# A change to a kernel

A Trainium2 kernel in Tile. Each change is traced through the code before it is run; then its result is given, and at the end why.

## The inputs

From the reference program:

~~~python
D_MODEL = 1024
BATCH = 1
SEQ = 1024
DEPTH = 2
N_A_LAYERS = DEPTH // 2
N_B_LAYERS = DEPTH - N_A_LAYERS
RET_HEADS = 4
RET_QK_DIM = 256
RET_V_DIM = 512
RET_WIDTH = RET_HEADS * RET_V_DIM
RET_QK_WIDTH = RET_HEADS * RET_QK_DIM
RET_CHUNK = 128
ROPE_BASE = 10000.0
SB_HEADS = 8
SB_QK_DIM = 128
SB_V_DIM = 256
SB_QK_WIDTH = SB_HEADS * SB_QK_DIM
SB_WIDTH = SB_HEADS * SB_V_DIM
SB_BLOCK = 128
EPS = 1e-6
kernel_name = "yoco_retention_stickbreaking_hybrid"
_drawn_inputs = setup_inputs
def setup_inputs(seed: int = 0) -> dict:
    key = jax.random.key(seed)
    ks = jax.random.split(key, 12)
    d = D_MODEL
    ret_in_cols = 2 * RET_QK_WIDTH + 2 * RET_WIDTH
    sb_in_cols = SB_QK_WIDTH + SB_WIDTH
    kv_cols = SB_QK_WIDTH + SB_WIDTH
    def gain(k, shape):
        return 1.0 + 0.02 * jax.random.normal(k, shape, jnp.float32)
    def dense(k, shape, fan_in):
        return jax.random.normal(k, shape, jnp.float32) * (fan_in ** -0.5)
    return {
        "x": jax.random.normal(ks[0], (BATCH, SEQ, d), jnp.float32),
        "ret_norm_pre": gain(ks[1], (N_A_LAYERS, d)),
        "ret_w_in": dense(ks[2], (N_A_LAYERS, d, ret_in_cols), d),
        "ret_w_out": dense(ks[3], (N_A_LAYERS, RET_WIDTH, d), RET_WIDTH),
        "ret_norm_post": gain(ks[4], (N_A_LAYERS, d)),
        "kv_norm": gain(ks[5], (d,)),
        "w_kv": dense(ks[6], (d, kv_cols), d),
        "sb_norm_pre": gain(ks[7], (N_B_LAYERS, d)),
        "sb_w_in": dense(ks[8], (N_B_LAYERS, d, sb_in_cols), d),
        "sb_w_out": dense(ks[9], (N_B_LAYERS, SB_WIDTH, d), SB_WIDTH),
        "sb_norm_post": gain(ks[10], (N_B_LAYERS, d)),
    }
def setup_inputs(seed=0):
    import zlib
    import numpy as np
    out = dict(_drawn_inputs(seed))
    spreads = {}
    factors = {'ret_norm_post': 3.309, 'kv_norm': 4.223, 'sb_norm_pre': 4.375, 'sb_norm_post': 5.052}
    for name, (base, spread) in spreads.items():
        noise = np.random.default_rng([zlib.crc32(name.encode()), seed]).standard_normal(out[name].shape)
        drawn = base * np.exp(spread * noise) if base else spread * noise
        out[name] = __import__('jax').numpy.asarray(drawn.astype(out[name].dtype))
    for name, factor in factors.items():
        out[name] = (out[name] * factor).astype(out[name].dtype)
    return out
~~~

## The kernel

This version passes the check below. Parts that the changes do not touch are left out, as marked.

~~~python
import math
from contextlib import ExitStack
import numpy as np
import concourse.bass as bass
import concourse.tile as tile
from concourse import mybir
from concourse._compat import with_exitstack
F32 = mybir.dt.float32
F32R = mybir.dt.float32r
AF = mybir.ActivationFunctionType
ALU = mybir.AluOpType
D = 1024
SEQ = 1024
HT = 512
NH = 4
QK = 256
VD = 512
NPAIR = 4
EPS = 1e-6
GAMMA = [math.exp(math.log1p(-(2.0 ** (-5.0 - h)))) for h in range(NH)]
SKEW = 2
LEAD = 2
QSCALE = 1.0 / math.sqrt(128.0)
G_PRE, G_POST, G_KV, G_SB, G_SBPOST = range(5)
@with_exitstack
def trunk(ctx, tc, xT, wts, gains, trig, ident_in, cols, out):
    nc = tc.nc
    sb = ctx.enter_context(tc.tile_pool(name="sb", bufs=1))
    ps = ctx.enter_context(tc.tile_pool(name="ps", bufs=1, space=bass.MemoryType.PSUM))
    dr = ctx.enter_context(tc.tile_pool(name="dr", bufs=1, space=bass.MemoryType.DRAM))
    BUFS = dict(xh=8, tab=2, wraw=6, whl=3, S=2, qk=1, v=4, vo=4, oT=1, A=5, sgn=2, AT=3,
                ko=2, sg=4, f2=6, acc=2, small=24, col=8, sc0=1, sc1=1, sc2=1, sc3=1, ma=2, mb=2, z=2, o=2)
    cnt = [0]
    def S(tag, shape, dt=F32):
        cnt[0] += 1
        return sb.tile([128] + list(shape), dt, tag=tag, name=f"{tag}{cnt[0]}", bufs=BUFS[tag])
    def PS(tag):
        cnt[0] += 1
        return ps.tile([128, 512], F32, tag=tag, name=f"p{tag}{cnt[0]}", bufs=BUFS[tag])
    def DRAM(name, dt):
        return dr.tile([128, 1024], dt, tag=name, name=name)
    def hl(tag):
        return S(tag, [2, 512], F32R)
    def f32(ap):
        return ap.bitcast(F32)
    def dma(dst, src, eng=nc.sync):
        eng.dma_start(dst.bitcast(F32), src.bitcast(F32))
    keep = tc.keep_in_program_order
    V, A_, G, MM = nc.vector, nc.scalar, nc.gpsimd, nc.tensor.matmul
    gn = sb.tile([128, 48], F32, name="gn")
    dma(gn[:, 0:40], gains)
    cc = sb.tile([128, 32], F32, name="cc")
    mhalf = sb.tile([128, 8], F32, name="mhalf")
    V.memset(mhalf[:], -0.5)
    warm = sb.tile([128, 8], F32, name="warm")
    A_.activation(warm[:], mhalf[:], AF.Sigmoid)
    ident = sb.tile([128, 128], F32, name="ident")
    identr = sb.tile([128, 128], F32R, name="identr")
    onesr = sb.tile([128, 128], F32R, name="onesr")
    ones = sb.tile([128, 128], F32, name="ones")
    V.memset(ones[:], 1.0)
    banks4 = ("ma", "ma", "mb", "mb")
    def late_constants():
        dma(ident[:], ident_in)
        dma(cc[:], cols)
        V.tensor_copy(identr[:], ident[:])
        V.tensor_copy(onesr[:], ones[:])
    def gcol(which, c):
        return gn[:, which * 8 + c:which * 8 + c + 1]
    def unit(idx, gain=None):
        w = S("whl", [2, 1024], F32R)
        for c in range(2):
            o = 512 * c
            raw = S("wraw", [512])
            dma(raw[:], wts[idx, :, o:o + 512])
            for a, b, g in [(p[0] - o, p[1] - o, p[2]) for p in gain if o <= p[0] < o + 512] if gain else [(0, 512, None)]:
                split((w[:, 0, o + a:o + b], w[:, 1, o + a:o + b]), raw[:, a:b], g)
        return w
    def mm3(p, lh, ll, rh, rl, start, stop, goes_on=False):
        kw = dict(skip_group_check=True) if goes_on else {}
        MM(p, lh, rh, start=start, stop=False, **kw)
        MM(p, lh, rl, start=False, stop=False, **kw)
        MM(p, ll, rh, start=False, stop=stop, **kw)
    class Chunks(list):
        def __init__(self, chunks, pre=None):
            super().__init__(chunks)
            self.pre = pre
        def __getitem__(self, i):
            x = super().__getitem__(i)
            return Chunks(x, None if i.start else self.pre) if isinstance(i, slice) else x
        def __add__(self, other):
            turn = self[-2]
            def both():
                other.pre()
                turn()
            return Chunks(list(self)[:-2] + [both, self[-1]] + list(other), self.pre)
    def ahead(n, make):
        box = {}
        def get(u):
            if u < n and u not in box:
                box[u] = make(u)
            return box.get(u)
        return get
    def proj(base, xh, typ, evac, gain=None):
        box = {}
        get = ahead(4, lambda kk: unit(base + kk, gain(kk) if gain else None))
        def chunk(j):
            kk, half, c = j // 4, j // 2 % 2, j % 2
            i = 2 * kk + c
            if j == 0:
                box["b"] = [PS(n) for n in banks4]
            w, x, banks = get(kk), xh[i], box["b"]
            if j % 4 == LEAD:
                get(kk + 1)
            for b in (2 * half, 2 * half + 1):
                bl = slice(128 * b, 128 * b + 128)
                if typ == "N":
                    n = slice(512 * c + 128 * b, 512 * c + 128 * b + 128)
                    mm3(banks[b][:], w[:, 0, n], w[:, 1, n], x[:, 0, :], x[:, 1, :], i == 0, i == 7)
                else:
                    n = slice(512 * c, 512 * c + 512)
                    mm3(banks[b][:], x[:, 0, bl], x[:, 1, bl], w[:, 0, n], w[:, 1, n], i == 0, i == 7)
            if j >= 12 and c:
                evac(2 * half, banks)
        return Chunks([lambda j=j: chunk(j) for j in range(16)], lambda: get(0))
    def outproj(base, oT, y_d, first, acc=None, tags=None):
        box = {}
        get = ahead(4, lambda ng: unit(base + ng))
        def sum_so_far(c):
            y = S("f2", [512])
            if not first:
                dma(y[:], y_d[c])
            return y
        sums = ahead(8, sum_so_far)
        def chunk(j):
            c, half = divmod(j, 2)
            ng, b = divmod(c, 2)
            w = get(ng)
            if j % 4 == LEAD:
                get(ng + 1)
            if half == 0:
                box["p"] = PS(tags[c % 4] if tags and c < 4 else banks4[c % 4])
                sums(c)
                if not first:
                    sums(c + 1)
                    sums(c + 2)
            p, y = box["p"], sums(c)
            for e in (2 * half, 2 * half + 1):
                n = slice(256 * e + 128 * b, 256 * e + 128 * b + 128)
                mm3(p[:], w[:, 0, n], w[:, 1, n], oT()[e][:, 0, :], oT()[e][:, 1, :], e == 0, e == 3)
            if half == 0:
                return
            if first:
                A_.activation(y[:], p[:], AF.Copy)
            else:
                V.tensor_tensor(y[:], p[:], y[:], ALU.add)
            dma(y_d[c], y[:])
            if acc is not None:
                sumsq(acc, y[:], c)
        return Chunks([lambda j=j: chunk(j) for j in range(16)], lambda: get(0))
    def merge(main, *sides, nxt=None):
        done = [0] * len(sides)
        for i, m in enumerate(main):
            if nxt and nxt.pre and i == len(main) - 2:
                nxt.pre()
            m()
            for k, (steps, lead, tail) in enumerate(sides):
                n = len(main) - lead - tail
                upto = min(len(steps), len(steps) * max(0, i + 1 - lead) // n)
                while done[k] < upto:
                    steps[done[k]]()
                    done[k] += 1
    def sumsq(acc, src, c):
        if c == 0:
            acc.append(S("acc", [512]))
            A_.activation(acc[0][:], src, AF.Square)
        else:
            t = S("f2", [512])
            A_.activation(t[:], src, AF.Square)
            G.tensor_tensor(acc[0][:], acc[0][:], t[:], ALU.add)
    def rstd_col(acc):
        p = PS("z")
        for b in range(4):
            MM(p[:, b:b + 1], acc[:, 128 * b:128 * b + 128], ones[:, 0:1], start=True, stop=True)
        ms = S("small", [4])
        V.tensor_scalar(ms[:], p[:, 0:4], 1.0 / D, EPS, ALU.mult, ALU.add)
        col = S("col", [4])
        G.tensor_tensor(col[:], ms[:], mhalf[:, 0:4], ALU.pow)
        return col
    def diag(col):
        d = hl("sgn")
        for b in range(4):
            n = slice(128 * b, 128 * b + 128)
            V.tensor_scalar(d[:, 0, n], ident[:], col[:, b:b + 1], None, ALU.mult)
            V.scalar_tensor_tensor(d[:, 1, n], ident[:], col[:, b:b + 1], f32(d[:, 0, n]), ALU.mult, ALU.subtract)
        return d
    def keep_row(d):
        p = PS("z")
        for l in range(2):
            MM(p[:], onesr[:], d[:, l, :], start=l == 0, stop=l == 1)
        row = S("acc", [512])
        A_.activation(row[:], p[:], AF.Copy)
        return row
    def split(dst, src, scale=None):
        if scale is None:
            A_.activation(dst[0], src, AF.Copy)
            V.tensor_tensor(dst[1], src, f32(dst[0]), ALU.subtract)
        else:
            A_.activation(dst[0], src, AF.Copy, scale=scale)
            V.scalar_tensor_tensor(dst[1], src, scale, f32(dst[0]), ALU.mult, ALU.subtract)
    def flat(x):
        return x[:, :, :].rearrange("p a b -> p (a b)")
    st_d = [[DRAM(f"st{h}{d}", F32R) for d in range(2)] for h in range(NH)]
    y_d = [[dr.tile([128, 512], F32, tag=f"y{t}{c}", name=f"y{t}{c}") for c in range(8)] for t in range(2)]
    h_d = [[DRAM(f"h{t}{c}", F32) for c in range(4)] for t in range(2)]
    k_d = [DRAM(f"k{h}", F32R) for h in range(8)]
    v_d = [[DRAM(f"v{p}{b}", F32R) for b in range(4)] for p in range(NPAIR)]
    class Ctx:
        pass
    xp = xT.rearrange("(c k p) t -> k p c t", c=2, k=4, p=128)
    def a_load(t, i, tag):
        raw = S(tag, [1024])
        dma(raw[:].rearrange("p (c t) -> p c t", c=2), xp[i][:, :, HT * t:HT * t + HT])
        return raw
    def a_prep(t):
        X = Ctx()
        X.xh, X.T, X.raw = [None] * 8, [None] * 4, [None] * 4
        X.cos, X.sin = S("tab", [512]), S("tab", [512])
        def tables():
            dma(X.cos[:], trig[0, :, HT * t:HT * t + HT])
            dma(X.sin[:], trig[1, :, HT * t:HT * t + HT])
        tags = ["A"] * 5 + ["AT"] * 3
        def norm(k):
            i, c = k % 4, k // 4
            if t and c == 0:
                X.raw[i] = a_load(t, i, "S")
                if i == 3:
                    tables()
            src = X.raw[i][:, 512 * c:512 * c + 512]
            V.scalar_tensor_tensor(src, src, gcol(G_PRE, k), X.row[:], ALU.mult, ALU.mult)
            x = X.xh[k] = hl("xh")
            split((x[:, 0, :], x[:, 1, :]), src)
        def sums(i):
            raw = X.raw[i]
            q = [raw[:, 256 * n:256 * n + 256] for n in range(4)]
            X.T[i] = []
            a, b = S("f2", [2, 256]), S("f2", [2, 256])
            V.tensor_tensor(a[:, 0], q[0], q[1], ALU.subtract)
            V.tensor_tensor(a[:, 1], q[2], a[:, 0], ALU.subtract)
            V.tensor_tensor(b[:, 0], q[2], q[0], ALU.subtract)
            V.tensor_tensor(b[:, 1], q[3], a[:, 1], ALU.subtract)
            for f in (a, b):
                x = S(tags.pop(0), [2, 2, 256], F32R)
                split((x[:, :, 0, :], x[:, :, 1, :]), f[:])
                X.T[i] += [x[:, 0], x[:, 1]]
        if t:
            return X, [f for i in range(4) for f in (lambda i=i: norm(i), lambda i=i: norm(4 + i), lambda i=i: sums(i))]
        first = Ctx()
        first.xh = [None] * 8
        def load(k):
            i, c = k % 4, k // 4
# ... lines 262 to 265 left out
            if k == 0:
                first.o = S("oT", [4, 2, 512], F32R)
            if k == 4:
                first.o = S("qk", [4, 2, 512], F32R)
            x = first.xh[k] = first.o[:, k % 4]
            split((x[:, 0, :], x[:, 1, :]), src, gcol(G_PRE, k))
            if k == 0:
                first.acc = S("acc", [512])
                A_.activation(first.acc[:], src, AF.Square)
            else:
                f = S("f2", [512])
                A_.activation(f[:], src, AF.Square)
                V.tensor_tensor(first.acc[:], first.acc[:], f[:], ALU.add)
        def stat1():
            tables()
            first.col = rstd_col(first.acc)
        def stat2():
            first.d = diag(first.col)
        def stat3():
            X.row = keep_row(first.d)
        return X, first, [lambda k=k: load(k) for k in range(8)], \
            [stat1, stat2, stat3] + [lambda k=k: norm(k) for k in range(8)], [lambda i=i: sums(i) for i in range(4)]
    def a_stats(t):
        box = {}
        def sq(i):
            for k in (2 * i - 2, 2 * i - 1):
                if k < 0:
                    continue
                raw = box[k]
                if k == 0:
                    box["acc"] = S("acc", [512])
                    A_.activation(box["acc"][:], raw[:], AF.Square)
                else:
                    A_.activation(raw[:], raw[:], AF.Square)
                    G.tensor_tensor(box["acc"][:], box["acc"][:], raw[:], ALU.add)
            for k in (2 * i, 2 * i + 1):
                if k < 8:
                    raw = box[k] = S("sg", [512])
                    dma(raw[:], xT[128 * k:128 * k + 128, HT * t:HT * t + HT])
        def col():
            box["col"] = rstd_col(box["acc"])
        def dia():
            box["d"] = diag(box["col"])
        def row():
            rowh[0] = keep_row(box["d"])
# ... lines 311 to 321 left out
    class AHead:
        def __init__(self, t, h, X):
            self.t, self.h, self.X, self.base = t, h, X, 16 * h
        def qk(self):
# ... lines 326 to 335 left out
        def vput(self, tb, src, c):
            x = self.v[tb] = hl("v")
            split((x[:, 0, :], x[:, 1, :]), src, c)
        def gput(self, tb, src):
            g = self.sg[tb] = S("sg", [512])
            A_.activation(g[:], src, AF.Sigmoid)
            V.tensor_tensor(g[:], src, g[:], ALU.mult)
        def first_v(self, X):
            self.v = [None] * 4
            def evac(n, bv):
                vc = S("small", [4])
                V.tensor_tensor(vc[:], X.col[:], cc[:, 4 * self.h:4 * self.h + 4], ALU.mult)
                for b in (n, n + 1):
                    self.vput(b, bv[b][:], vc[:, b:b + 1])
            return proj(self.base + 4, X.xh, "V", evac)
        def first_g(self):
            self.sg = [None] * 4
            def evac(n, bg):
                for b in (n, n + 1):
                    self.gput(b, bg[b][:])
            return proj(self.base + 8, self.X.xh, "V", evac)
        def vg(self):
            X, base, h = self.X, self.base, self.h
            self.v, self.sg = [None] * 4, [None] * 4
            box = {"S": [None, None]}
            def left(n, i):
                w = S("whl", [2, 1024], F32R)
                if n == 5:
# ... lines 364 to 366 left out
                    def load(which, kk):
                        raw = S("wraw", [512])
                        dma(raw[:], wts[base + 4 + 4 * which + kk, :, cl])
                        return raw[:]
# ... lines 371 to 390 left out
                return w
            def right(n, kt, tb):
                tl = slice(128 * tb, 128 * tb + 128)
                if n in (1, 2, 3):
                    x, o = X.xh[kt + (0 if n == 1 else 4)], 0 if n == 3 else 256
                    return [x[:, l, o + 128 * tb:o + 128 * tb + 128] for l in range(2)]
                return [X.T[kt][{5: 0, 6: 1, 7: 2, 4: 3}[n]][:, l, tl] for l in range(2)]
            def copy(p):
                c = S("f2", [512])
                A_.activation(c[:], p[:], AF.Copy)
                return c
            def plus(c, p):
                V.tensor_tensor(c[:], p[:], c[:], ALU.add)
                return c[:]
# ... lines 405 to 438 left out
            return Chunks([lambda n=n, i=i, kk=kk: chunk(n, i, kk) for n, i in order for kk in range(2)], lambda: get(0))
        def out(self, y_d, acc=None, tags=None):
            return outproj(self.base + 12, lambda: self.oT, y_d, self.h == 0, acc, tags)
        def scores(self):
# ... lines 443 to 481 left out
            def state_in():
                for d in range(2):
                    s = hl("ko")
                    dma(flat(s), st_d[h][d][:])
                    self.state.append(s)
# ... lines 487 to 508 left out
            def normed():
                ib, p, r, nb = late.pop(0)
                if ib % 2 == 0:
                    self.on2 = S("sgn", [1024])
                on = self.on2[:, 512 * (ib % 2):512 * (ib % 2) + 512]
                A_.activation(on, p[:], AF.Identity, scale=r[:], bias=nb[:])
                self.on.append(on)
# ... lines 516 to 521 left out
        def begin(self):
            steps = self.mix()
            self.left = steps[self.nmix:]
            return steps[:self.nmix]
        def rest(self):
            return self.left if self.nmix else self.mix()
        def tail(self):
            return self.rest() + self.gate(), 1, 4
        def gate(self):
            o = S("qk" if self.h == NH - 1 else "oT", [4, 2, 512], F32R)
            self.oT = [o[:, e] for e in range(4)]
            def step(ib):
                on = self.on[ib]
                V.tensor_tensor(on, on, self.sg[ib][:], ALU.mult)
                pt = PS("z")
                il = slice(128 * ib, 128 * ib + 128)
                for e in range(4):
                    nc.tensor.transpose(pt[:, 128 * e:128 * e + 128], on[:, 128 * e:128 * e + 128], ident[:])
                split((o[:, :, 0, il], o[:, :, 1, il]), pt[:].rearrange("p (e n) -> p e n", e=4))
            return [lambda ib=ib: step(ib) for ib in range(4)]
    def a_post(t, y_d, acc):
        box = {}
        def stat1():
            box["col"] = rstd_col(acc[0])
        def stat2():
            box["d"] = diag(box["col"])
        def row():
            box["rows"] = keep_row(box["d"])
            box["acc"] = S("acc", [512])
        def load(k):
            y, raw = box[k] = pair(k) if t else (S("vo", [512]), S("vo", [512]))
            dma(y[:], y_d[k])
            dma(raw[:], xT[128 * k:128 * k + 128, HT * t:HT * t + HT])
        def add(k):
            c2, c = divmod(k, 2)
            y, raw = box[k]
            V.scalar_tensor_tensor(y[:], y[:], gcol(G_POST, k), box["rows"][:], ALU.mult, ALU.mult)
            (V if t else G).tensor_tensor(y[:], y[:], raw[:], ALU.add)
            dma(h_d[t][c2][:, 512 * c:512 * c + 512], y[:])
        def square(k):
            y, raw = box[k]
            if k == 0:
                A_.activation(box["acc"][:], y[:], AF.Square)
            else:
                A_.activation(raw[:], y[:], AF.Square)
                G.tensor_tensor(box["acc"][:], box["acc"][:], raw[:], ALU.add)
        def stat3():
            colh[t] = rstd_col(box["acc"])
        return [stat1, stat2, row] + in_turn(8, 3 if t else 0, load, add, square) + [stat3]
    def in_turn(n, lead, load, add, square=None):
        def step(k):
            if k == 0:
                for i in range(lead):
# ... lines 575 to 583 left out
    def pair(k):
        if k % 3 == 2:
            return S("tab", [512]), S("tab", [512])
        x = S("S", [2, 512])
        return x[:, 0], x[:, 1]
    def c_prep(t):
        X = Ctx()
        X.xh = [None] * 8
        box = {}
        def load(k):
            c2, c = divmod(k, 2)
            if c == 0:
                raw = box["raw"] = S("A", [2, 512])
                dma(flat(raw), h_d[t][c2][:])
                V.tensor_tensor(raw[:], raw[:], rowh[0][:].unsqueeze(1).broadcast_to([128, 2, 512]), ALU.mult)
            x = X.xh[k] = hl("xh")
            split((x[:, 0, :], x[:, 1, :]), box["raw"][:, c])
        return X, [lambda k=k: load(k) for k in range(8)]
    def c_stats(t):
        box = {}
        def dia():
            box["d"] = diag(colh[t])
        def row():
            rowh[0] = keep_row(box["d"])
        return [dia, row]
    def gkq(kk):
        return [(512 * c + 256 * s, 512 * c + 256 * s + 256, gcol((G_KV, G_SB)[s], 2 * kk + c))
                for c in range(2) for s in range(2)]
    def gone(which):
        return lambda kk: [(512 * c, 512 * c + 512, gcol(which, 2 * kk + c)) for c in range(2)]
    class CPair:
        def __init__(self, t, pr, X):
            self.t, self.pr, self.X, self.base, self.off = t, pr, X, 64 + 16 * pr, HT * t
            self.oT = [None] * 4
            self.A = [[], []]
# ... lines 619 to 632 left out
            def evac(n, bv):
                for b in (n, n + 1):
                    x = S("v", [2, 2, 256], F32R)
                    pv = bv[b][:].rearrange("p (h e) -> p h e", h=2)
                    split((x[:, :, 0, :], x[:, :, 1, :]), pv)
                    self.v.append(x)
                    if self.t == 0:
                        dma(v_d[self.pr][b][:], x[:].rearrange("p h l e -> p (h l e)"))
            return proj(self.base + 4, self.X.xh, "V", evac, gone(G_KV))
        def gproj(self):
            self.sg = []
            def evac(n, bg):
                for b in (n, n + 1):
                    g = S("sg", [512])
                    A_.activation(g[:], bg[b][:], AF.Sigmoid)
                    V.tensor_tensor(g[:], bg[b][:], g[:], ALU.mult)
                    self.sg.append(g)
            return proj(self.base + 8, self.X.xh, "N", evac, gone(G_SB))
        def out(self, y_d, acc=None):
            return outproj(self.base + 12, lambda: self.oT, y_d, self.pr == 0, acc)
        def rows(self, hh):
            box = {}
            def row(tb, part):
# ... lines 656 to 660 left out
                W = off + w
# ... lines 662 to 678 left out
        def tail(self):
            self.gate0()
            st, gate = self.mix(1)
            return st + [gate], 3, 1
        def mix(self, hh):
# ... lines 684 to 686 left out
            box = {}
            def turn(i):
                own, s = blocks[i]
                t0 = s if own else 0
# ... lines 691 to 703 left out
            def mul(i):
# ... lines 705 to 709 left out
                for e in range(2):
                    el = slice(128 * e, 128 * e + 128)
                    mm3(box["po"][e][:, tl], vh[:, el], vl[:, el], at[i][:, 0, tl], at[i][:, 1, tl], i == 0, i == nb - 1)
            def step(i):
                if i < nb:
                    turn(i)
                if i >= SKEW:
                    mul(i - SKEW)
# ... lines 718 to 725 left out
            return [lambda i=i: step(i) for i in range(nb + SKEW)], gate
    def c_post(t, y_d, acc):
        box = {}
        def stat1():
            box["col"] = rstd_col(acc[0])
        def stat2():
            box["d"] = diag(box["col"])
        def row():
            box["rows"] = keep_row(box["d"])
        def load(k):
            c2, c = divmod(k, 2)
            y, raw = box[k] = pair(k)
            dma(y[:], y_d[k])
            dma(raw[:], h_d[t][c2][:, 512 * c:512 * c + 512])
        def add(k):
            y, raw = box[k]
            V.scalar_tensor_tensor(y[:], y[:], gcol(G_SBPOST, k), box["rows"][:], ALU.mult, ALU.mult)
            V.tensor_tensor(y[:], y[:], raw[:], ALU.add)
            dma(out[128 * k:128 * k + 128, HT * t:HT * t + HT], y[:])
        return [stat1, stat2, row] + in_turn(8, 2, load, add)
    def finish(t, P, y_d):
        w = [[None, None] for _ in range(4)]
        hs, y, acc, box = [], [], S("acc", [512]), {}
# ... lines 749 to 757 left out
        def fetch():
            f = S("oT", [8, 512])
            for c in range(8):
                dma(f[:, c], y_d[c])
                y.append(f[:, c])
# ... lines 763 to 788 left out
        def row(th):
            box["row"] = PS("z")
            MM(box["row"][:, :256], ones[:], box["d"][:, :256], start=True, stop=True)
        def write(th, k):
            tl = slice(256 * th, 256 * th + 256)
            h = hs[k // 2][:, 512 * (k % 2) + 256 * th:512 * (k % 2) + 256 * th + 256]
            V.scalar_tensor_tensor(y[k][:, tl], y[k][:, tl], gcol(G_SBPOST, k), box["row"][:, :256], ALU.mult, ALU.mult)
            (G if th == 0 or k in (0, 2, 4) else V).tensor_tensor(y[k][:, tl], y[k][:, tl], h, ALU.add)
            dma(out[128 * k:128 * k + 128, HT * t + 256 * th:HT * t + 256 * th + 256], y[k][:, tl])
        def post(th):
            return [lambda: col(th), lambda: row(th)] + [lambda k=k: write(th, k) for k in range(8)]
# ... lines 800 to 802 left out
    def run():
        phases = [("A", 0), ("A", 1), ("C", 0), ("C", 1)]
        X, first, load, norm, sums = a_prep(0)
        post, pend = [], []
        def go(main, sides=None):
            if pend:
                m, s = pend.pop()
                merge(m, *(s() if s else []), nxt=main)
            if main is not None:
                pend.append((main, sides))
        for ip, (kind, t) in enumerate(phases):
            yd, last = y_d[ip % 2], None
            nxt = phases[ip + 1] if ip + 1 < len(phases) else None
            n0, n1, n2 = 4, 5, 2
            post3 = [post[:n0], post[n0:n0 + n1], post[n0 + n1:n0 + n1 + n2], post[n0 + n1 + n2:]]
# ... lines 818 to 820 left out
            for u in range(4):
                if kind == "A":
                    H = AHead(t, u, X)
                    if u == 0 and ip == 0:
                        main = H.first_v(first)
                        load[0]()
                        for k in range(8):
# ... lines 828 to 833 left out
                            if k > 2:
                                norm[k - 3]()
                        go(H.qk(), lambda: [(norm[5:], 0, 4)])
                        go(H.first_g(), lambda H=H: [(H.scores(), 6, 0), (sums, 0, 6)])
                        H.nmix = 0
                        last = H
                        continue
                    elif u == 0:
                        go(H.qk())
                    else:
                        n = 7 if ip == 0 and u == 1 else 8
                        go(H.qk(), lambda L=last, n=n: [(L.rest(), 0, n), (L.gate(), 18 - n, 2)])
                        held = last.out(yd, None, None if u < 3 else ("ma",) * 4)
                        go(held if u < 3 else held[:4],
                           lambda H=H, L=last, u=u, side=(pre if u == 2 and nxt[0] == "A" else post[:5] if u == 1 else post[7:10] if u == 2 else pre, 0, 2 if u < 3 else 0):
                           [(L.give, 0, 12 if u < 3 else 0), side, (H.scores(), 5, 1) if u < 3 else ([], 0, 0)])
                        held = held[4:]
                    H.nmix = 3 if t else 2
                    go(H.vg(), lambda H=H, u=u, more=post[5:7] if u == 1 else post[10:] if u == 2 else []:
                       [([], 0, 0) if 0 < u < 3 else (H.scores(), 3, 15), (H.begin(), 20, 0), (more, 4, 8)])
                    last = H
                else:
                    P = CPair(t, u, X)
                    if u == 0:
                        go(P.kqproj())
                        go(P.vproj(), lambda P=P: [(P.rows(0), 2, 0), (post3[0], 5, 0)])
                    else:
                        def ends(L=last, more=post3[2] if u == 1 else []):
                            L.gate0()
                            st, gate = L.mix(1)
                            return [(st + [gate], 6, 2), (more, 0, 4)]
                        go(P.kqproj(), ends)
                        held = last.out(yd)
                        if u < 3:
                            go(held + P.vproj(), lambda P=P, more=(post3[3], 4, 0) if u == 1 else (pre, 8, 8): [(P.rows(0), 4, 8), more])
                        else:
                            go(P.vproj(), lambda P=P: [(P.rows(0), 4, 4)])
                    def weigh(P=P, u=u):
                        st, gate = P.mix(0)
                        P.gate0 = gate
                        return [(st + P.rows(1), 5 if u == 0 else 0, 0), (post3[1] if u == 0 else [], 2, 0)]
                    go(P.gproj(), weigh)
                    last = P
            acc = []
            if nxt:
                go(held, lambda L=last: [L.tail(), (load[:n], 0, 0)])
                X, load = (a_prep if nxt[0] == "A" else c_prep)(nxt[1])
                X.row = rowh[0]
                n = len(load) // 2
                go(last.out(yd, acc), lambda L=last, load=load, n=n: [(L.give if kind == "A" else [], 0, 12), (load[n:], 0, 4)])
                post = (a_post if kind == "A" else c_post)(t, yd, acc)
            else:
                go(None)
                prep, fetch, (first, second), post = finish(t, last, yd)
                merge(held, last.tail(), (prep, 0, 0))
                fetch()
                merge(first)
                merge(second, (post(0), 1, 1))
                for s in post(1):
                    s()
    with tc.manual_schedule(engines={mybir.EngineType.DVE}):
        run()
def _shape_constants():
    half = QK // 2
    inv = (np.float32(1.0) / (np.float32(10000.0) ** (np.arange(half, dtype=np.float32) / np.float32(half)))).astype(np.float32)
    ang = (np.arange(SEQ, dtype=np.float32)[None, :] * inv[:, None]).astype(np.float32)
    trig = np.stack([np.cos(ang.astype(np.float64)), np.sin(ang.astype(np.float64))]).astype(np.float32)
    cols = np.zeros((128, 32), np.float64)
    p = np.arange(128, dtype=np.float64)
    for h in range(NH):
        for b in range(4):
            lg = math.log1p(-(2.0 ** (-5.0 - h)))
            t = 128 * b + p
            cols[:, 4 * h + b] = np.exp(-lg * t)
            cols[:, 16 + 4 * h + b] = EPS * 256.0 * np.exp(-2.0 * lg * t)
    return trig, np.eye(128, dtype=np.float32), cols.astype(np.float32)
def _in_units(w):
    return w.reshape(4, 2, 128, 512).transpose(0, 2, 1, 3).reshape(4, 128, 1024)
def _out_units(w):
    return w.reshape(4, 128, 4, 256).transpose(2, 1, 0, 3).reshape(4, 128, 1024)
def kernel(x, ret_norm_pre, ret_w_in, ret_w_out, ret_norm_post, kv_norm, w_kv,
           sb_norm_pre, sb_w_in, sb_w_out, sb_norm_post):
    import concourse.bacc as bacc
    from concourse.bass_utils import run_bass_kernel_spmd
    x = np.asarray(x)
    wi, wo = np.asarray(ret_w_in)[0], np.asarray(ret_w_out)[0]
    wk, si, so = np.asarray(w_kv), np.asarray(sb_w_in)[0], np.asarray(sb_w_out)[0]
    units = []
    for h in range(NH):
        a, b = 256 * h, 512 * h
        units += [_in_units(np.concatenate([wi[:, a:a + 256], wi[:, 1024 + a:1280 + a]], axis=1)),
                  _in_units(wi[:, 2048 + b:2560 + b]), _in_units(wi[:, 4096 + b:4608 + b]),
                  _out_units(wo[b:b + 512])]
    for p in range(NPAIR):
        a, b = 256 * p, 512 * p
        units += [_in_units(np.concatenate([wk[:, a:a + 256], si[:, a:a + 256]], axis=1)),
                  _in_units(wk[:, 1024 + b:1536 + b]), _in_units(si[:, 1024 + b:1536 + b]),
                  _out_units(so[b:b + 512])]
    gains = np.stack([np.asarray(g).reshape(8, 128) for g in
                      (ret_norm_pre, ret_norm_post, kv_norm, sb_norm_pre, sb_norm_post)])
    trig, ident, cols = _shape_constants()
    ins = {
        "xT": np.ascontiguousarray(x[0].T),
        "wts": np.ascontiguousarray(np.concatenate(units)),
        "gains": np.ascontiguousarray(gains.transpose(2, 0, 1).reshape(128, 40)),
        "trig": trig,
        "ident": ident,
        "cols": cols,
    }
    nc = bacc.Bacc("TRN2", target_bir_lowering=False, num_devices=1, dynamic_dma_scratch_size=1024)
    arrays, args = {}, []
    for name, a in ins.items():
        arrays[f"in_{name}_dram"] = a
        args.append(nc.dram_tensor(f"in_{name}_dram", a.shape, mybir.dt.from_np(a.dtype), kind="ExternalInput").ap())
    args.append(nc.dram_tensor("out_0_dram", (D, SEQ), F32, kind="ExternalOutput").ap())
    with tile.TileContext(nc) as tc:
        trunk(tc, *args)
    r = run_bass_kernel_spmd(nc, [arrays], core_ids=[0])
    return np.ascontiguousarray(r.results[0]["out_0_dram"].T)[None]
~~~

## The check

Each version is built for the chip and then run in the instruction-level simulator with its race detector on. The run must end, and the outputs must be finite and agree with the reference within bounds. A version can fail by a data race, a semaphore race, a deadlock, NaN or inf, wrong values, a read of memory that it has not written, or a refusal by the build. The simulator fills memory that was never written with NaN and refuses most reads of bytes that still belong to an earlier tile. Tile gives a tile its slot at its first write; tiles of one tag take their slots in the order in which the code first writes them, while other ready work may be reordered; a deadlock over slots is found when the kernel is built.

## Change 1, to the kernel above

~~~diff
--- before.py
+++ after.py
@@ -22,9 +22,377 @@
 LEAD = 2
 QSCALE = 1.0 / math.sqrt(128.0)
 G_PRE, G_POST, G_KV, G_SB, G_SBPOST = range(5)
+PEE, ACTE, DVEE, POOLE, SPE = range(5)
+ENGINES = ("tensor", "scalar", "vector", "gpsimd", "sync")
+LAG = {(PEE, ACTE): 37, (PEE, DVEE): 38, (PEE, SPE): 31, (PEE, POOLE): 60,
+       (ACTE, PEE): 53, (ACTE, DVEE): 33, (ACTE, POOLE): 68, (ACTE, SPE): 26,
+       (DVEE, PEE): 55, (DVEE, ACTE): 34, (DVEE, POOLE): 79, (DVEE, SPE): 28,
+       (POOLE, PEE): 55, (POOLE, ACTE): 33, (POOLE, DVEE): 34, (POOLE, SPE): 27,
+       (SPE, PEE): 40, (SPE, ACTE): 23, (SPE, DVEE): 24, (SPE, POOLE): 73}
+OVERLAP = (0, 100, 80, 45, 0)
+DMA_SPARE = 300.0
+class Tile:
+    def __init__(self, pool, shape, dt, name, tag=None, bufs=None, psum=False, dram=False):
+        self.pool, self.shape, self.dt, self.name, self.tag, self.bufs = pool, list(shape), dt, name, tag, bufs
+        self.psum, self.dram = psum, dram
+        self.real, self.log, self.users, self.left = None, [], 0, 0
+        self.at = None
+        n = math.prod(self.shape[1:])
+        self.grain = 64 if n > 64 else 1
+        self.view = View(self, (), np.arange(n, dtype=np.int32).reshape([1] + self.shape[1:]))
+    def ap(self):
+        if self.real is None:
+            kw = dict(tag=self.tag, bufs=self.bufs) if self.bufs else {}
+            self.real = self.pool.tile(self.shape, self.dt, name=self.name, **kw)
+        return self.real
+class View:
+    def __init__(self, tile, chain, cells):
+        self.tile, self.chain, self.cells = tile, chain, cells
+    def _to(self, step, cells):
+        return View(self.tile, self.chain + (step,), cells)
+    def __getitem__(self, k):
+        ks = k if isinstance(k, tuple) else (k,)
+        return self._to(("__getitem__", (k,), {}), self.cells[(slice(None),) + ks[1:]])
+    def bitcast(self, dt):
+        return self._to(("bitcast", (dt,), {}), self.cells)
+    def unsqueeze(self, n):
+        return self._to(("unsqueeze", (n,), {}), np.expand_dims(self.cells, n))
+    def broadcast_to(self, shape):
+        return self._to(("broadcast_to", (shape,), {}), self.cells)
+    def rearrange(self, how, **kw):
+        left, right = how.split("->")
+        a, b = _groups(left), _groups(right)
+        sizes = dict(kw)
+        x = self.cells
+        for g, n in zip(a, x.shape):
+            known = math.prod(sizes[v] for v in g if v in sizes and v != "p")
+            free = [v for v in g if v not in sizes]
+            if free:
+                sizes[free[0]] = n // known
+        names = [v for g in a for v in g]
+        x = x.reshape([sizes[v] for v in names])
+        x = x.transpose([names.index(v) for g in b for v in g])
+        x = x.reshape([math.prod(sizes[v] for v in g) for g in b])
+        return self._to(("rearrange", (how,), kw), x)
+    def mask(self):
+        t = self.tile
+        if t.psum:
+            return 1
+        m = 0
+        for c in np.unique(self.cells // t.grain):
+            m |= 1 << int(c)
+        return m
+    def size(self):
+        return self.cells.size
+    def ap(self):
+        x = self.tile.ap()
+        for name, a, kw in self.chain:
+            x = x[a[0]] if name == "__getitem__" else getattr(x, name)(*a, **kw)
+        return x
+def _groups(t):
+    out, inner = [], None
+    for w in t.replace("(", " ( ").replace(")", " ) ").split():
+        if w == "(":
+            inner = []
+        elif w == ")":
+            out.append(inner)
+            inner = None
+        elif inner is not None:
+            inner.append(w)
+        else:
+            out.append([w])
+    return out
+def _real(x):
+    return x.ap() if isinstance(x, View) else x
+class Op:
+    pass
+class Recorder:
+    def __init__(self, nc):
+        self.nc, self.ops, self.last_weights = nc, [], None
+        for e, name in enumerate(ENGINES):
+            setattr(self, name, Engine(self, e, name))
+    def tile(self, pool, shape, dt, name, **kw):
+        return Tile(pool, shape, dt, name, **kw).view
+    def add(self, engine, method, args, kw):
+        o = Op()
+        o.i, o.engine, o.method, o.args, o.kw = len(self.ops), engine, method, args, kw
+        views = [x for x in list(args) + list(kw.values()) if isinstance(x, View)]
+        out = args[0]
+        o.deps, o.tiles = set(), []
+        for x in views:
+            if x.tile not in o.tiles:
+                o.tiles.append(x.tile)
+        for x in views:
+            t, m, w = x.tile, x.mask(), x is out
+            for j, jm, jw in t.log:
+                if jm & m and (w or jw):
+                    o.deps.add(j)
+        for x in views:
+            t, m, w = x.tile, x.mask(), x is out
+            if w:
+                t.log = [(j, jm & ~m, jw) for j, jm, jw in t.log if jm & ~m]
+            t.log.append((o.i, m, w))
+        o.deps.discard(o.i)
+        self.cost(o, out, [x for x in views if x is not out])
+        for t in o.tiles:
+            t.users += 1
+        self.ops.append(o)
+    def cost(self, o, out, ins):
+        e, m, kw = o.engine, o.method, o.kw
+        n = out.size() if isinstance(out, View) else ins[0].size()
+        psum = any(x.tile.psum for x in ins)
+        small = sum(1 for x in ins[1:] if x.size() <= 4 < n)
+        o.port, o.step = False, 0
+        if e == SPE:
+            o.bytes, o.store = n * 512, not isinstance(out, View) or out.tile.dram
+            o.took = 385
+            return
+        if e == PEE:
+            fp = ins[0].tile.dt == F32 and m == "transpose"
+            w = (id(ins[0].tile), ins[0].chain) if m == "matmul" else (id(ins[0].tile), 0)
+            key = (ins[0].tile.name, int(ins[0].cells.flat[0]))
+            new, self.last_weights = key != self.last_weights, key
+            if m == "transpose":
+                pace = 109 if fp else 62
+            elif ins[0].tile.dt == F32:
+                pace = 224 if n == 1 else 1.6 * n
+            else:
+                pace = n * 0.4434 if n >= 256 else max(n * 0.4434, 112 if new else 57)
+            o.step, o.took = pace, pace + 162
+            return
+        if e == ACTE:
+            base = 171 + 0.833 * n if psum else 212 + 0.805 * n
+            o.took = base + (80 if small == 1 else 180 if small else 0)
+        elif e == DVEE:
+            if m == "tensor_tensor_scan":
+                o.took, o.port = 225 + 2.0 * n, True
+            elif m in ("tensor_tensor", "scalar_tensor_tensor"):
+                two = sum(1 for x in ins if x.size() > 4) > 1
+                o.port = two and not psum
+                o.took = (208 if m[0] == "s" and not psum else 147) + 1.046 * n
+            elif m == "bn_stats":
+                o.took = 692
+            else:
+                o.took = 140 + 1.05 * n
+        else:
+            o.port = True
+            if m == "affine_select":
+                o.took = 180 + 0.89 * n
+            elif kw.get("op") == ALU.pow or ALU.pow in o.args:
+                o.took = 390 + 160 * n
+            else:
+                o.took = 186 + 2.16 * n
+        o.step = o.took - OVERLAP[e]
+    def emit(self, order):
+        for o in order:
+            f = getattr(getattr(self.nc, ENGINES[o.engine]), o.method)
+            f(*[_real(a) for a in o.args], **{k: _real(v) for k, v in o.kw.items()})
+class Engine:
+    def __init__(self, rec, e, name):
+        self._rec, self._e, self._name = rec, e, name
+    def __getattr__(self, method):
+        return lambda *a, **kw: self._rec.add(self._e, method, a, kw)
+def in_turn_of_buffers(ops):
+    left, users = {}, {}
+    for o in ops:
+        for t in o.tiles:
+            users[t] = users.get(t, 0) + 1
+    live, placed, put, waiting = {}, [None] * len(ops), [], []
+    def fits(o):
+        if any(placed[j] is None for j in o.deps):
+            return False
+        return all(t in left or not t.bufs or live.get(t.tag, 0) < t.bufs for t in o.tiles)
+    def place(o):
+        placed[o.i] = len(put)
+        put.append(o)
+        for t in o.tiles:
+            if t.bufs:
+                if t not in left:
+                    left[t] = users[t]
+                    live[t.tag] = live.get(t.tag, 0) + 1
+                left[t] -= 1
+                if not left[t]:
+                    live[t.tag] -= 1
+    for o in ops:
+        waiting.append(o)
+        k = 0
+        while k < len(waiting):
+            if fits(waiting[k]):
+                place(waiting.pop(k))
+                k = 0
+            else:
+                k += 1
+    assert not waiting
+    for k, o in enumerate(put):
+        o.deps = {placed[j] for j in o.deps}
+    for k, o in enumerate(put):
+        o.i = k
+    return put
+class Plan:
+    def __init__(self, ops):
+        self.ops = ops
+        n = len(ops)
+        self.succ = [[] for _ in ops]
+        for o in ops:
+            for j in o.deps:
+                self.succ[j].append(o.i)
+        users, self.turn = {}, {}
+        for o in ops:
+            o.gets = [t for t in o.tiles if t.bufs]
+            for t in o.tiles:
+                if t.bufs:
+                    if t not in users:
+                        users[t] = []
+                        self.turn.setdefault(t.tag, []).append(t)
+                    users[t].append(o.i)
+        self.users = users
+        self.reuse = [[] for _ in ops]
+        for seq in self.turn.values():
+            for k in range(seq[0].bufs, len(seq)):
+                first = users[seq[k]][0]
+                ends = sorted((users[t] for t in seq[:k]), key=lambda u: u[-1])
+                for j in ends[k - seq[0].bufs]:
+                    if j < first:
+                        self.reuse[j].append(first)
+    def limits(self, when, end):
+        late = [0.0] * len(self.ops)
+        for o in reversed(self.ops):
+            x = when[o.i] if o.engine == PEE else end
+            took = 2800 if o.engine == SPE else o.took
+            for j in self.succ[o.i]:
+                x = min(x, late[j] - took - 40)
+            for j in self.reuse[o.i]:
+                x = min(x, late[j] - took - 40)
+            late[o.i] = x
+        return late
+    def run(self, late, look=True):
+        ops = self.ops
+        n = len(ops)
+        need = [len(o.deps) for o in ops]
+        ready = [0.0] * n
+        end = [0.0] * n
+        start = [0.0] * n
+        waiting = [[] for _ in ENGINES]
+        pe = [o.i for o in ops if o.engine == PEE]
+        at_pe = 0
+        free = [0.0] * 5
+        port = {DVEE: 0.0, POOLE: 0.0}
+        server = 0.0
+        slots = {tag: [0.0] * seq[0].bufs for tag, seq in self.turn.items()}
+        next_turn = {tag: 0 for tag in self.turn}
+        left = {t: len(u) for t, u in self.users.items()}
+        last = dict.fromkeys(self.users, 0.0)
+        since = {}
+        for o in ops:
+            if not need[o.i] and o.engine != PEE:
+                waiting[o.engine].append(o.i)
+        order = []
+        def possible(i):
+            o = ops[i]
+            r = ready[i]
+            for t in o.gets:
+                if t in since:
+                    r = max(r, since[t])
+                    continue
+                s = slots[t.tag]
+                if not s or self.turn[t.tag][next_turn[t.tag]] is not t:
+                    return None
+                m = min(s) + 35
+                if m > r:
+                    r = m
+            return r
+        def best(e):
+            if e == PEE:
+                if at_pe == len(pe) or need[pe[at_pe]]:
+                    return None
+                r = possible(pe[at_pe])
+                return None if r is None else (max(r, free[e]), pe[at_pe])
+            c = []
+            for i in waiting[e]:
+                r = possible(i)
+                if r is not None:
+                    c.append((max(r, free[e]), late[i], i))
+            if not c:
+                return None
+            t0 = min(c)[0]
+            t, l, i = min((x for x in c if x[0] <= t0 + 30), key=lambda x: (x[1], x[2]))
+            if look:
+                step = 385 if e == SPE else ops[i].step
+                for x in c:
+                    if t < x[0] < t + step and x[1] < l and x[1] < t + step:
+                        if l > x[0] + (385 if e == SPE else ops[x[2]].step):
+                            t, l, i = x
+                            step = 385 if e == SPE else ops[i].step
+            return t, i
+        while len(order) < n:
+            pick = None
+            for e in range(5):
+                b = best(e)
+                if b and (pick is None or b < pick):
+                    pick = b
+            assert pick, "nothing can go on"
+            t, i = pick
+            o = ops[i]
+            e = o.engine
+            if e == SPE:
+                server = max(t + 1200, server) + o.bytes / 300.0
+                end[i] = server + (217 if o.store else 717) + DMA_SPARE
+                free[e] = t + 385
+            else:
+                took = o.took
+                if o.port:
+                    other = POOLE if e == DVEE else DVEE
+                    if port[other] > t:
+                        took += port[other] - t
+                    port[e] = t + took - 60
+                end[i] = t + took
+                free[e] = t + (o.step if e == PEE else took - OVERLAP[e])
+            start[i] = t
+            order.append(i)
+            if e == PEE:
+                at_pe += 1
+            else:
+                waiting[e].remove(i)
+            for tl in o.gets:
+                if tl not in since:
+                    s = slots[tl.tag]
+                    since[tl] = min(s) + 35
+                    s.remove(min(s))
+                    next_turn[tl.tag] += 1
+                left[tl] -= 1
+                last[tl] = max(last[tl], end[i])
+                if not left[tl]:
+                    slots[tl.tag].append(last[tl])
+            for j in self.succ[i]:
+                need[j] -= 1
+                f = ops[j].engine
+                ready[j] = max(ready[j], end[i] + LAG[e, f] if e != f else free[e] if e == PEE else end[i] + 20)
+                if not need[j] and ops[j].engine != PEE:
+                    waiting[ops[j].engine].append(j)
+        return order, start, end
+    def best(self, rounds=3):
+        ops = self.ops
+        when, t = [0.0] * len(ops), 6000.0
+        for o in ops:
+            if o.engine == PEE:
+                when[o.i] = t
+                t += o.step
+        found = None
+        for _ in range(rounds):
+            late = self.limits(when, t + 9000.0)
+            order, start, end = self.run(late)
+            if found is None or max(end) < found[0]:
+                found = (max(end), [ops[i] for i in order], start)
+            for o in ops:
+                if o.engine == PEE:
+                    when[o.i] = start[o.i]
+                    t = start[o.i]
+            print('sched', max(end), 'last pe', t)
+        return found
 @with_exitstack
 def trunk(ctx, tc, xT, wts, gains, trig, ident_in, cols, out):
-    nc = tc.nc
+    rec = Recorder(tc.nc)
+    nc = rec
     sb = ctx.enter_context(tc.tile_pool(name="sb", bufs=1))
     ps = ctx.enter_context(tc.tile_pool(name="ps", bufs=1, space=bass.MemoryType.PSUM))
     dr = ctx.enter_context(tc.tile_pool(name="dr", bufs=1, space=bass.MemoryType.DRAM))
@@ -33,31 +401,30 @@
     cnt = [0]
     def S(tag, shape, dt=F32):
         cnt[0] += 1
-        return sb.tile([128] + list(shape), dt, tag=tag, name=f"{tag}{cnt[0]}", bufs=BUFS[tag])
+        return rec.tile(sb, [128] + list(shape), dt, f"{tag}{cnt[0]}", tag=tag, bufs=BUFS[tag])
     def PS(tag):
         cnt[0] += 1
-        return ps.tile([128, 512], F32, tag=tag, name=f"p{tag}{cnt[0]}", bufs=BUFS[tag])
+        return rec.tile(ps, [128, 512], F32, f"p{tag}{cnt[0]}", tag=tag, bufs=BUFS[tag], psum=True)
     def DRAM(name, dt):
-        return dr.tile([128, 1024], dt, tag=name, name=name)
+        return rec.tile(dr, [128, 1024], dt, name, dram=True)
     def hl(tag):
         return S(tag, [2, 512], F32R)
     def f32(ap):
         return ap.bitcast(F32)
     def dma(dst, src, eng=nc.sync):
         eng.dma_start(dst.bitcast(F32), src.bitcast(F32))
-    keep = tc.keep_in_program_order
     V, A_, G, MM = nc.vector, nc.scalar, nc.gpsimd, nc.tensor.matmul
-    gn = sb.tile([128, 48], F32, name="gn")
+    gn = rec.tile(sb, [128, 48], F32, "gn")
     dma(gn[:, 0:40], gains)
-    cc = sb.tile([128, 32], F32, name="cc")
-    mhalf = sb.tile([128, 8], F32, name="mhalf")
+    cc = rec.tile(sb, [128, 32], F32, "cc")
+    mhalf = rec.tile(sb, [128, 8], F32, "mhalf")
     V.memset(mhalf[:], -0.5)
-    warm = sb.tile([128, 8], F32, name="warm")
+    warm = rec.tile(sb, [128, 8], F32, "warm")
     A_.activation(warm[:], mhalf[:], AF.Sigmoid)
-    ident = sb.tile([128, 128], F32, name="ident")
-    identr = sb.tile([128, 128], F32R, name="identr")
-    onesr = sb.tile([128, 128], F32R, name="onesr")
-    ones = sb.tile([128, 128], F32, name="ones")
+    ident = rec.tile(sb, [128, 128], F32, "ident")
+    identr = rec.tile(sb, [128, 128], F32R, "identr")
+    onesr = rec.tile(sb, [128, 128], F32R, "onesr")
+    ones = rec.tile(sb, [128, 128], F32, "ones")
     V.memset(ones[:], 1.0)
     banks4 = ("ma", "ma", "mb", "mb")
     def late_constants():
@@ -211,7 +578,7 @@
     def flat(x):
         return x[:, :, :].rearrange("p a b -> p (a b)")
     st_d = [[DRAM(f"st{h}{d}", F32R) for d in range(2)] for h in range(NH)]
-    y_d = [[dr.tile([128, 512], F32, tag=f"y{t}{c}", name=f"y{t}{c}") for c in range(8)] for t in range(2)]
+    y_d = [[rec.tile(dr, [128, 512], F32, f"y{t}{c}", dram=True) for c in range(8)] for t in range(2)]
     h_d = [[DRAM(f"h{t}{c}", F32) for c in range(4)] for t in range(2)]
     k_d = [DRAM(f"k{h}", F32R) for h in range(8)]
     v_d = [[DRAM(f"v{p}{b}", F32R) for b in range(4)] for p in range(NPAIR)]
@@ -891,8 +1258,10 @@
                 merge(second, (post(0), 1, 1))
                 for s in post(1):
                     s()
-    with tc.manual_schedule(engines={mybir.EngineType.DVE}):
-        run()
+    run()
+    end, order, start = Plan(in_turn_of_buffers(rec.ops)).best()
+    with tc.manual_schedule():
+        rec.emit(order)
 def _shape_constants():
     half = QK // 2
     inv = (np.float32(1.0) / (np.float32(10000.0) ** (np.arange(half, dtype=np.float32) / np.float32(half)))).astype(np.float32)
~~~

### Trace

1. The diff, hunk by hunk.
- Hunk 1: adds `Tile`, `View`, `Recorder`, `Engine`, `in_turn_of_buffers`, `Plan`. Every call is recorded with cell masks, reordered by a cost model, then emitted. All tags, PSUM tags and DRAM tiles pass through it.
- Hunk 2: `S`, `PS`, `DRAM` and the constants (`gn`, `cc`, `mhalf`, `warm`, `ident`, `identr`, `onesr`, `ones`) become lazy tiles; `keep` is removed. Shapes and `BUFS` are unchanged.
- Hunk 3: `y_d` becomes lazy DRAM tiles without a tag.
- Hunk 4: `run()` only records; `rec.emit(order)` runs under `tc.manual_schedule()` with no engine list.

2. Does the recorder see each write? `out = args[0]` and `w = x is out` compare View objects.
- `V.memset(mhalf[:], -0.5)`, `MM(p, lh, rh, ...)` and `nc.tensor.transpose(pt[...], ...)` write `args[0]`.
- `dma` writes `dst.bitcast(F32)`, a fresh View, first argument.
- In `V.tensor_tensor(on, on, ...)` one object is both operands, so both count as writes. A write depends on every overlapping log entry, which covers the read.
- In `V.tensor_tensor(y[:], p[:], y[:], ...)` the second `y[:]` is a separate read entry. Deps are gathered before the log is updated, so the earlier writer is caught.
- An output passed by keyword such as an accumulator would count as a read. The printed calls pass only `scale`, `bias` and matmul flags by keyword. The bodies of mix and score are left out.

3. Are the masks right? `grain = 64 if n > 64 else 1`.
- A `whl` tile [128, 2, 1024] has n = 2048, 32 grains. `w[:, 0, 0:512]` covers bits 0–7; `w[:, 1, 512:1024]` covers cells 1536–2047, bits 24–31.
- `gn` has n = 48, grain 1. `gcol(4, 7)` is cell 39, inside the `0:40` written by the DMA.
- The gate's `o[:, :, 0, il]` for ib = 3 covers cells e·1024 + 384..511, whole grains.
- Pruning, `jm & ~m`, drops an older entry only after the new write has taken it as a dependency, so order carries on by transitivity even for a partial grain.
- PSUM returns mask 1. Each matmul into a tile then depends on the one before, and each reader on the last writer.

4. Does `rearrange` run on cells whose partition size is 1? For `"p (c t) -> p c t"`, c=2, cells (1, 1024): p is free, 1 // 1 = 1; t = 1024 // 2 = 512. For `"p h l e -> p (h l e)"` on (1, 2, 2, 256), the result is (1, 1024). `broadcast_to` keeps the (1, 1, 512) cells of `rowh[0]`, the true footprint. `ap()` replays the chain on the real tile, so the emitted operands are those of the passing version.

5. Are DRAM round trips ordered? `y_d[c]` is handed whole: `dma(y[:], y_d[c])` and `dma(y_d[c], y[:])`. Both become Views of one `Tile` through `bitcast`. Head 0 stores; head 1's load depends on that store; head 1's store depends on that load. With `yd = y_d[ip % 2]`, phase 2's first store into `y_d[0][c]` depends on `a_post`'s load of phase 0. `xT`, `wts` and `trig` are plain read-only APs. The printed stores into `out` are disjoint: `c_post` takes columns 0–511 in row blocks 128k, and `write` takes columns 512 + 256·th. Emission order is a topological order of these deps, and Tile derives its semaphores from the emitted accesses, which gives completion order rather than queue order.

6. Do the untagged tiles alias? `ap()` passes `tag` and `bufs` only `if self.bufs`, so `y_d`, `st_d`, `h_d`, `k_d`, `v_d` get `name` alone. All are created through one line, `self.real = self.pool.tile(...)`. The constants of the passing version were created with `name=` and no tag, but under their own variable names. Whether the default tag follows `name` or the assigned variable is builder behaviour. A shared tag with `bufs=1` would show as a slot deadlock at build, since `gn` lives to the end. The names are all distinct, and the verdict does not rest on this point.

7. Can `in_turn_of_buffers` reorder TensorE accumulation? `fits` needs all deps placed and a free slot, `live.get(t.tag, 0) < t.bufs`. A delayed op drags its dependents along. In `proj`, `banks4` takes ma twice and mb twice. Chunk j = 0 writes banks 0 and 1 with `start` at i = 0; j = 2 starts banks 2 and 3; j = 13 and 15 evacuate. Each `PS` tile is 512 fp32, one full bank. The Trainium skill, "PSUM — Partial Sum Buffer", says a starting matmul clears bits only over its own bank, and matmuls complete in program order. Groups in different tiles can interleave, and groups within a tile keep their chain from step 3. If the tags sc0–sc3 took 4 banks by `BUFS`, with ma, mb, z and o at 2 each, that would be 12 in all against 8 banks. The passing code has the same table, so not every entry is a PSUM tag in use. The lines using sc and o are left out, and the diff changes no tag.

8. One op first-touching two tiles of one tag would pass `fits` with one free slot. A first touch is a write, and each op writes one tile, so one slot per op suffices.

9. Can the plan deadlock over slots? `possible` returns None unless `self.turn[t.tag][next_turn[t.tag]] is t` and `slots[t.tag]` is non-empty. A slot returns only at `if not left[tl]`, after the last user has been appended to `order`. Take `acc` with 2 slots: the third tile's first write follows every user of one earlier tile in `order`. `run` always has a move. The earliest unscheduled op of `put` has its deps done, heads `pe` if on TensorE, and is next in its tag's turn. Ops run early cannot take a slot out of turn, so its tag holds no more live tiles than in `put`. All engine queues are subsequences of one total order. Every data wait points backward in it.

10. The remaining slot question: Tile may pick a different slot than the plan's `min(s)`. If it waits on one particular earlier tile, say the tile k − bufs of that tag, that tile's last user could sit later on the same queue. The printed code shows only that some slot is released earlier in the order, which suits allocation from a free pool. How `manual_schedule()` without `engines` allocates is not shown.

11. Missing names: `keep` is deleted with no use removed, and no printed line calls it. `LAG` has all 20 cross-engine pairs. `cost` for a store into `out` uses `ins[0].size()`, valid since the source is a View. A store with SPE returns before `OVERLAP`.

12. Weighing. No missing dependency, illegal operand or changed value turned up. Arithmetic is untouched, and accumulation order per tile is kept. The possible faults, ranked, are a build-time slot deadlock (steps 6 and 10) and then a keyword output in left-out code (step 2); neither is shown by the printed lines. The riskiest new access is the first write of a tile into a reused slot under a fixed order on all engines. It is closed by `if not s or self.turn[t.tag][next_turn[t.tag]] is not t: return None` together with `slots[tl.tag].append(last[tl])`. The forecast is a pass.

Verdict before the run: it passes the check (chance of passing: 66 in 100).

### Result

The version passed the check.

## Why change 1 passed

A near version deadlocked:

~~~text
DeadlockException: Deadlock detected!
Tile S1561_141 (needed by I-142, InstDMACopy from kernel.py::189) is waiting for a slot of tag 'S' of pool 'sb' (bufs=2); all of that tag's slots are held by S13_81, S3_77.
If the tiles on a line above must be live at the same time, raise bufs= for their tag or give some of them another tag.
  line 1315, in kernel: with tile.TileContext(nc) as tc:
~~~

From that version to this one:

~~~diff
--- before.py
+++ after.py
@@ -239,10 +239,9 @@
         users, self.turn = {}, {}
         for o in ops:
-            o.gets, o.puts = [], []
+            o.gets = [t for t in o.tiles if t.bufs]
             for t in o.tiles:
                 if t.bufs:
                     if t not in users:
                         users[t] = []
-                        o.gets.append(t)
                         self.turn.setdefault(t.tag, []).append(t)
                     users[t].append(o.i)
@@ -284,4 +283,5 @@
         left = {t: len(u) for t, u in self.users.items()}
         last = dict.fromkeys(self.users, 0.0)
+        since = {}
         for o in ops:
             if not need[o.i] and o.engine != PEE:
@@ -292,4 +292,7 @@
             r = ready[i]
             for t in o.gets:
+                if t in since:
+                    r = max(r, since[t])
+                    continue
                 s = slots[t.tag]
                 if not s or self.turn[t.tag][next_turn[t.tag]] is not t:
@@ -352,13 +355,13 @@
                 waiting[e].remove(i)
             for tl in o.gets:
-                s = slots[tl.tag]
-                s.remove(min(s))
-                next_turn[tl.tag] += 1
-            for tl in o.tiles:
-                if tl.bufs:
-                    left[tl] -= 1
-                    last[tl] = max(last[tl], end[i])
-                    if not left[tl]:
-                        slots[tl.tag].append(last[tl])
+                if tl not in since:
+                    s = slots[tl.tag]
+                    since[tl] = min(s) + 35
+                    s.remove(min(s))
+                    next_turn[tl.tag] += 1
+                left[tl] -= 1
+                last[tl] = max(last[tl], end[i])
+                if not left[tl]:
+                    slots[tl.tag].append(last[tl])
             for j in self.succ[i]:
                 need[j] -= 1
~~~

The weak point is slot allocation under `tc.manual_schedule()`. The deciding rule comes from the check's description and the message, not a skill page: a tile takes its slot at its first write in emitted order.

Some tiles are filled in disjoint halves by independent ops. `pair(k)` splits an `S` tile unless `k % 3 == 2`; for `t` = 1, `a_post` loads one half from `y_d[k]` and the other with `dma(raw[:], xT[...])`. The second load has no recorded dependency, so it enters `waiting` at the start.

In the near version only a tile's first user in the `put` order got `o.gets.append(t)`. A second-half load faced no slot test and could be emitted at once. The message fits: `S1561_141` is wanted by DMA `I-142` while `S13_81` and `S3_77` hold both slots (`bufs=2`). The DMA is likely that `xT` load; the message does not name it. It likely blocks the queue that the holders' last users still depend on.

The test `if not s or self.turn[t.tag][next_turn[t.tag]] is not t` stood in both versions. What makes it hold here is `o.gets = [t for t in o.tiles if t.bufs]`, which puts every user under it, with `if tl not in since` giving the slot to whichever user comes first. Chip behaviour: not run.

The trace in hindsight. Step 9 misstates `possible`: a tile already in `since` skips both the turn test and the free-slot test. Step 9 decided it, but incompletely: "Ops run early cannot take a slot out of turn" holds because `o.gets` lists every buffered tile of every op, a line never quoted. The `turn` test that step 12 credits also stood in the deadlocking version, and halves written by independent DMAs were never examined.

Steps 2, 7 and 11 rested on left-out lines, steps 6 and 10 on unknown builder behaviour. The pass settles those doubts for build and simulator: no tag aliasing of untagged tiles, no slot deadlock, PSUM fits, no failing keyword output, no leftover `keep`.

To carry over. When a change reorders instructions with its own slot model, check that the slot test covers every op that could be emitted first on a tile, including dependency-free loads into one half of it, and not just the first user in program order.
